# A change to a kernel

A Trainium2 kernel in Tile for eight cores. Each change is traced through the code before it is run; then its result is given, and at the end why.

## The inputs

From the reference program:

~~~python
D_MODEL = 1024
BATCH = 1
SEQ = 512
DEPTH = 2
N_MIXERS = 2
D_FF = ((8 * D_MODEL // 3 + 127) // 128) * 128
HALF_STEP = 0.5
RMS_EPS = 1e-6
MASK_VALUE = -1e30
NSA_HEAD_DIM = 64
NSA_HEADS = D_MODEL // NSA_HEAD_DIM
NSA_KV_HEADS = NSA_HEADS // 4
NSA_GROUP = NSA_HEADS // NSA_KV_HEADS
CMP_BLOCK = 32
CMP_STRIDE = 16
CMP_HIDDEN = NSA_HEAD_DIM
SEL_BLOCK = 64
N_SELECT = 16
WINDOW = 512
Q_BLOCK = 32
FORCED_SCORE = 1e4
NSA_IN = NSA_HEADS * NSA_HEAD_DIM + 6 * NSA_KV_HEADS * NSA_HEAD_DIM + 3 * NSA_HEADS
RWKV_HEAD_DIM = 64
RWKV_HEADS = D_MODEL // RWKV_HEAD_DIM
DECAY_LORA = max(32, int(round(1.8 * D_MODEL ** 0.5 / 32)) * 32)
AAA_LORA = max(32, int(round(1.8 * D_MODEL ** 0.5 / 32)) * 32)
GATE_LORA = max(32, int(round(0.6 * D_MODEL ** 0.8 / 32)) * 32)
GN_EPS = 64e-5
RWKV_IN = 3 * D_MODEL + DECAY_LORA + AAA_LORA + GATE_LORA
kernel_name = 'hybrid_nsa_rwkv7_macaron_sandwich'
_first_inputs = setup_float32
_narrow_inputs = setup_float32
~~~

## The kernel

This version passes the check below. Parts that the changes do not touch are left out, as marked.

~~~python
import math
import ml_dtypes
import numpy as np
import concourse.bass as bass
import concourse.tile as tile
from concourse import mybir
ACT = mybir.ActivationFunctionType
ALU = mybir.AluOpType
AX = mybir.AxisListType
BF = mybir.dt.bfloat16
F32 = mybir.dt.float32
NEG = -1e30
S = 512
HT = 256
NCH = S // HT
J = HT // 8
NP = HT // 128
FS = 352
MT = [(0, 128), (128, 128), (256, 96)]
RMS_EPS = 1e-6
GN_EPS = 64e-5
LN2 = math.log(2.0)
# ... lines 23 to 40 left out
LIMIT = [2, 2, 2, 2, 2, 2]
def _bf(a):
    return np.ascontiguousarray(np.asarray(a, np.float32).astype(ml_dtypes.bfloat16))
def _constants():
# ... lines 45 to 58 left out
    blk = (r[:, None] // 16 == r[None, :] // 16).astype(np.float32)
    both = lambda m: np.concatenate([m, m], 0)
    scan = np.ones((128, HT), np.float32)
    scan[:, ::64] = 0.0
# ... lines 63 to 77 left out
    def krows(p, branch):
        rows = np.zeros((9, len(p)), np.float32)
        rows[branch] = 1.0
        for j in range(3):
            rows[3 + 2 * j] = (p // 256) * 256
            rows[4 + 2 * j] = p % 256
        return rows
# ... lines 85 to 97 left out
def kernel(tc: tile.TileContext, ins: dict, outs: list) -> None:
# ... lines 99 to 104 left out
    GR = [list(range(8))]
    pid = nc.partition_id()
    out = outs[0]
    V, A, T = nc.vector, nc.scalar, nc.tensor
    from contextlib import ExitStack
    with ExitStack() as es:
        pool = es.enter_context(tc.sbuf_pool(name="keep", bufs=1))
        work = es.enter_context(tc.sbuf_pool(name="work", bufs=2))
        psum = es.enter_context(tc.psum_pool(name="psum", bufs=1))
        def keep(name, shape, dt=BF):
            return pool.tile(shape, dt, name=name)
        def wk(tag, shape, dt=BF, bufs=2):
            return work.tile(shape, dt, name=tag, tag=tag, bufs=bufs)
        def ps(shape, dt=F32):
            return psum.tile(shape, dt, name="ps", tag="ps", bufs=5)
        warm = psum.tile([128, 512], F32, name="warm", tag="warm", bufs=1)
        def keep_warm(us):
            for _ in range(int(us / 0.131)):
                T.matmul(warm[:, 0:256], ident, first[:, 0:256], start=True, stop=True)
        def px(shape, dt=F32):
            return psum.tile(shape, dt, name="px", tag="px", bufs=2)
        A.preload_act_table_set("natural_log_exp_and_others")
        ld = nc.sync.dma_start
        tasks, clock, srcs, ready_flags, done_states = [], [0.0], {}, set(), []
        def add_task(gen, ready, prio, done):
            tasks.append([ready, prio, gen, done])
        wr = keep("wr", [128, 8, 3 * 128 + 288])
        xs = wr[:].rearrange("p k f -> p (k f)")[0:64, 1024:2048]
        RW = 3 * 128 + 288
        wr2 = keep("wr2", [128, 8, RW])
        xa = [wr2[:].rearrange("p k f -> p (k f)")[:, 1024 * t:1024 * t + 1024] for t in range(4)]
        for t in range(4):
            ld(out=xa[t], in_=ins["x"][0, 128 * t:128 * t + 128, :])
        first = keep("first", [128, 256])
        grow = keep("grow", [12, 1024])
        nc.scalar.dma_start(out=first[:], in_=first_d[:, :])
        GI = {}
        gains = ["ffn1_norm_pre", "ffn1_norm_post", "mix_norm_pre", "mix_norm_post", "ffn2_norm_pre", "ffn2_norm_post"]
        for n, k in enumerate(gains):
            for l in range(2):
# ... lines 145 to 149 left out
        def paced(inst):
            if gates:
                tc.add_manual_dep(inst.ins, gates[-1].name,
                                  mybir.DependencyInfo(mybir.DependencyClass.Sync, mybir.DependencyReason.DATA),
                                  reason="paced load")
        def load_gu(l, w, half):
            if half == 0:
                wgu[l, w] = pool.tile([128, 8, 2 * FS], BF, name=f"wgu{l}{w}", tag=f"wgu{w}", bufs=1)
            src = ins[f"ffn{w}_w_gu"][l]
            paced(ld(out=wgu[l, w][:, :, half * FS:(half + 1) * FS],
                     in_=src[:, bass.ds(pid * FS + half * 2816, FS)].rearrange("(k p) f -> p k f", p=128)))
        def load_dn(l, w):
            wdn[l, w] = pool.tile([128, 3, 1024], BF, name=f"wdn{l}{w}", tag=f"wdn{w}", bufs=1)
            src = ins[f"ffn{w}_w_down"][l]
            paced(ld(out=wdn[l, w][:, 0:2, :], in_=src[0:256, :].rearrange("(m p) d -> p m d", p=128)))
            paced(ld(out=wdn[l, w][0:96, 2, :], in_=src[256:352, :]))
        def queue_ffn(l, w):
            queue.append(lambda: load_gu(l, w, 0))
            queue.append(lambda: load_gu(l, w, 1))
            queue.append(lambda: load_dn(l, w))
        load_gu(0, 1, 0)
        load_gu(0, 1, 1)
        load_dn(0, 1)
        for n in range(1, 6):
            ld(out=grow[2 * n:2 * n + 2, :], in_=ins[gains[n]][:, :])
        for c in range(NCH):
            ld(out=xs[J * c:J * c + J], in_=ins["x"][0, bass.ds(pid * J + c * HT, J), :])
        big = keep("big", [128, big_np.shape[1]])
        ld(out=big[:], in_=big_d[:, :])
        def con(n):
            o, w = off[n]
            return big[:, o:o + w]
        ident = first[:, 0:128]
        mean1024 = first[:, 128:256]
        NW = 128 + 6 * 64 + 6
        wn = pool.tile([128, 8, NW], BF, name="wn", tag="wn", bufs=1)
# ... lines 186 to 192 left out
        wck = pool.tile([128, 32, 128], BF, name="wck", tag="wck", bufs=1)
# ... lines 194 to 202 left out
        ld(out=per[:, 64:128], in_=ins["nsa_pe_v"][0])
        kaug = [keep(f"kaug{b}", [73, 32 if b == 0 else S]) for b in range(3)]
        for b in range(3):
            w = kaug[b].shape[1]
            ld(out=kaug[b][64:73, :], in_=kaug_d[b, :, 0:w])
        qaug = [keep(f"qaug{c}", [73, 2, HT]) for c in range(NCH)]
        for c in range(NCH):
            ld(out=qaug[c][64:73, :, :],
               in_=qrows_d[bass.ds(pid * 9, 9), :].rearrange("r (h q) -> r h q", h=2))
        wno = keep("wno", [128, 1024])
        ld(out=wno[:], in_=ins["nsa_w_out"][0])
        queue_ffn(0, 2)
        rin = ins["rwkv_w_in"][0]
# ... lines 216 to 219 left out
        RI = {}
        for n, k in enumerate(["rwkv_w0", "rwkv_a0", "rwkv_k_k", "rwkv_k_a", "rwkv_gn_w", "rwkv_gn_b", "rwkv_r_k"]):
            RI[k] = n
        wro = keep("wro", [128, 1024])
        def load_rkv():
            for j in range(3):
                paced(ld(out=wr[:, :, 128 * j:128 * j + 128],
                         in_=rin[:, bass.ds(pid * 128 + 1024 * j, 128)].rearrange("(k p) f -> p k f", p=128)))
        def load_lora():
            paced(ld(out=wr[:, :, 384:672], in_=rin[:, 3072:3360].rearrange("(k p) f -> p k f", p=128)))
            paced(ld(out=mu[:], in_=ins["rwkv_mu"][0]))
            for k in list(RI)[:6]:
                paced(ld(out=rrow[RI[k]:RI[k] + 1, :], in_=ins[k][:, :]))
            paced(ld(out=rrow[6:7, :], in_=ins["rwkv_r_k"][0].rearrange("h n -> (h n)").unsqueeze(0)))
        def load_rest():
            paced(ld(out=wl2[0:64, :], in_=ins["rwkv_w_w2"][0]))
            paced(ld(out=wl2[64:128, :], in_=ins["rwkv_w_a2"][0]))
            paced(ld(out=wg2[:, 0, :], in_=ins["rwkv_w_g2"][0, 0:128, :]))
            paced(ld(out=wg2[0:32, 1, :], in_=ins["rwkv_w_g2"][0, 128:160, :]))
            paced(ld(out=wro[:], in_=ins["rwkv_w_out"][0]))
            add_task(rwkv_prepare(), 20.0, (0, 0), lambda: ready_flags.add("rwkv"))
        queue += [load_rkv, load_lora, load_rest]
        queue_ffn(1, 1)
        queue_ffn(1, 2)
        agb = [keep(f"agb{c}", [128, 8, 8 * J]) for c in range(NCH)]
        a2d = [keep(f"a2d{c}", [128, 8, 8 * J]) for c in range(NCH)]
        NSEM = 2 * NCH * 6
        cc = es.enter_context(tc.collective(
            replica_groups=GR, shared_outs=[t[:] for t in agb + a2d], sems=NSEM))
        sem_i = [0]
        def next_sem():
            sem_i[0] += 1
            return cc.sems[sem_i[0] - 1]
        def bc_tok(g):
            return g.unsqueeze(2).to_broadcast([128, 8, J])
        def v3(t):
            return t.rearrange("p (d j) -> p d j", j=J)
# ... lines 257 to 260 left out
        V.tensor_copy(gt[:, :, 0:2], pg[:])
        hres = [None] * NCH
        uc = keep("uc", [128, 8, S + 1])
        def first_norm(t):
            sq = wr[:].rearrange("p k f -> p (k f)")[:, 0:1024]
            ss = wk("x_ss", [128, 1], F32, bufs=4)
            A.activation(sq, xa[t], ACT.Square, accum_out=ss[:])
            A.activation(ss[:], ss[:], ACT.Ln, bias=RMS_EPS, scale=1.0 / 1024)
            A.activation(ss[:], ss[:], ACT.Exp, scale=-0.5)
            dg = wk("x_d", [128, 128], BF)
            V.tensor_scalar(dg[:], ident, ss[:], None, op0=ALU.mult)
            yield 0.0, 0.8
            g = gt[:, :, GI["ffn1_norm_pre", 0]]
            for half in range(2):
                pu = ps([128, 4, 128])
                ks = slice(4 * half, 4 * half + 4)
                for d in range(4 * half, 4 * half + 4):
                    T.matmul(pu[:, d % 4, :], xa[t][:, 128 * d:128 * d + 128], dg[:], start=True, stop=True)
                V.tensor_tensor(uc[:, ks, 1 + 128 * t:129 + 128 * t], pu[:],
                                g[:, ks].unsqueeze(2).to_broadcast([128, 4, 128]), op=ALU.mult)
            yield 1.2, 0.5
        def own_x():
            pt = px([128, 8, 64], BF)
            for d in range(8):
                T.transpose(pt[:, d, :], xs[:, 128 * d:128 * d + 128], ident[0:64, 0:64])
            for c in range(NCH):
                h = wk(f"h{c}", [128, HT], F32)
                V.tensor_copy(v3(h[:]), pt[:, :, J * c:J * c + J])
                hres[c] = h
            pgr = px([128, 8, 12], BF)
            for d in range(8):
                T.transpose(pgr[:, d, :], grow[0:12, 128 * d:128 * d + 128], ident[0:12, 0:12])
            V.tensor_copy(gt[:, :, 2:12], pgr[:, :, 2:12])
            for w in range(2):
                for l in range(2):
                    i = GI[f"ffn{w + 1}_norm_post", l]
                    V.tensor_scalar(ghalf[:, :, 2 * w + l:2 * w + l + 1], gt[:, :, i:i + 1], 0.5, None, op0=ALU.mult)
        ghalf = keep("ghalf", [128, 8, 4], F32)
        def gain(k, l):
            if k.startswith("ffn") and k.endswith("post"):
                w = 0 if k.startswith("ffn1") else 1
                return ghalf[:, :, 2 * w + l]
            return gt[:, :, GI[k, l]]
        def rstd_of(sq, tag):
            pm = px([128, J])
            for d in range(8):
                T.matmul(pm[:], mean1024, sq[:, J * d:J * d + J], start=d == 0, stop=d == 7)
            ln = wk("ln" + tag, [128, J], F32)
            A.activation(ln[:], pm[:], ACT.Ln, bias=RMS_EPS)
            rs = wk("rs" + tag, [128, J], F32)
            A.activation(rs[:], ln[:], ACT.Exp, scale=-0.5)
            return rs[:].unsqueeze(1).to_broadcast([128, 8, J])
# ... lines 313 to 325 left out
        def a2a_send(c, src):
            sem = next_sem()
            inc = cc.remote_dma_broadcast_einops(a2d[c][:], src[:], remote_sem=sem, rearrange="R p S f -> S p R f")
            cc.wait_inc(sem, inc, acquire=[a2d[c][:]])
# ... lines 330 to 346 left out
        def final_send(c):
            hb = wk(f"hb{c}", [128, HT], BF, bufs=1)
            G = HT // 128
# ... lines 350 to 364 left out
        def uview(c, k, first=False):
            if first:
                return uc[:, k, 1 + HT * c:1 + HT * (c + 1)]
            return agb[c][:, :, J * k:J * k + J]
        evac_i = [0]
        def evac(o, i, scale=None):
            evac_i[0] += 1
            if evac_i[0] % 2:
                if scale is None:
                    A.copy(o, i)
                else:
                    A.mul(o, i, scale)
            else:
                if scale is None:
                    V.tensor_copy(o, i)
                else:
                    V.tensor_scalar(o, i, scale, None, op0=ALU.mult)
        def project_out(c, pieces):
            src = wk(f"a2s{c}", [128, 8, HT], BF, bufs=1)
            sv = src[:].rearrange("p s (d j) -> p d s j", j=J)
            nb = 512 // HT
            ws = [pieces(d) for d in range(8)]
            banks = [ps([128, nb, HT]) for _ in range(8 // nb)]
            order = [range(len(ws[0]) - 1), [len(ws[0]) - 1]] if len(ws[0]) > 1 else [[0]]
            for part in order:
                for d in range(8):
                    for n in part:
                        T.matmul(banks[d // nb][:, d % nb, :], ws[d][n][0], ws[d][n][1], start=n == 0 and d % nb == 0,
                                 stop=n == len(ws[0]) - 1 and d % nb == nb - 1)
                    if part[-1] == len(ws[0]) - 1 and d % nb == nb - 1:
                        for i in range(nb):
                            evac(sv[:, d - nb + 1 + i], banks[d // nb][:, i, :].rearrange("p (s j) -> p s j", j=J))
            return src
        def ffn(l, w, c):
            W, D = wgu[l, w], wdn[l, w]
            hT = wk("hT", [128, 3, HT], BF, bufs=2)
            for m, (o, sz) in enumerate(MT):
                p = ps([128, 2, HT])
                for half in range(2):
                    for k in range(8):
                        T.matmul(p[:sz, half, :], W[:, k, half * FS + o:half * FS + o + sz], uview(c, k, l == 0 and w == 1),
                                 start=k == 0, stop=k == 7)
                    if half == 0:
                        yield 1.05, 0.0
                e = wk("ffe", [128, HT], BF, bufs=2)
                A.activation(e[:sz], p[:sz, 0, :], ACT.Exp, scale=-1.0)
                V.tensor_scalar(e[:sz], e[:sz], 1e18, None, op0=ALU.min)
                q = wk("ffl", [128, HT], F32, bufs=2)
                A.activation(q[:sz], e[:sz], ACT.Ln, bias=1.0)
                s = wk("ffs", [128, HT], BF, bufs=2)
                A.activation(s[:sz], q[:sz], ACT.Exp, scale=-1.0)
                g = wk("ffg", [128, HT], BF, bufs=2)
                V.tensor_tensor(g[:sz], p[:sz, 0, :], s[:sz], op=ALU.mult)
                V.tensor_tensor(hT[:sz, m, :], p[:sz, 1, :], g[:sz], op=ALU.mult)
                yield 1.05, 0.0 if m < 2 else 0.6
            srcs[c] = project_out(c, lambda d: [(D[:sz, m, 128 * d:128 * d + 128], hT[:sz, m, :])
                                                for m, (o, sz) in enumerate(MT)])
            yield 3.3, 1.2
        kcvc = keep("kcvc", [128, S])
        hid = keep("hid", [128, 32])
        vcmps = [keep(f"vcmp{c}", [32, 65]) for c in range(NCH)]
        vsel = [keep(f"vsel{b}", [128, 4, 65]) for b in range(2)]
        ngate = keep("gates", [128, 4, 6], F32)
        pbias = keep("pbias", [128, 2], F32)
        validf = keep("validf", [128, 2], F32)
        def nsa_prepare():
            for c in range(NCH):
                nc.gpsimd.memset(vcmps[c][:, 64:65], 1.0)
            for b in range(2):
                nc.gpsimd.memset(vsel[b][:, :, 64:65], 1.0)
            V.tensor_copy(validf[:], con("valid"))
            pp = px([128, 32], BF)
            T.transpose(pp[:], per[:], ident[0:32, 0:32])
            pet = keep("pet", [128, 32])
            V.tensor_copy(pet[:], pp[:])
            pb = px([128, 1])
            for i in range(32):
                T.matmul(pb[:], wck[:, i, :], pet[:, i:i + 1], start=i == 0, stop=i == 31)
            V.tensor_copy(pbias[:, 0:1], pb[:])
            V.tensor_scalar(pbias[:, 1:2], pb[:], -1.0, None, op0=ALU.mult)
        def nsa(c):
            q = qaug[c]
            lo = c * HT
            def proj(col, dst):
                for k in range(8):
                    T.matmul(dst, wn[:, k, col:col + 128], uview(c, k), start=k == 0, stop=k == 7)
            pq = ps([128, HT])
            proj(0, pq[:])
            A.mul(q[0:64, 0, :], pq[0:64, :], 0.125)
            V.tensor_scalar(q[0:64, 1, :], pq[64:128, :], 0.125, None, op0=ALU.mult)
            pk = ps([128, HT])
            proj(128, pk[:])
            A.copy(kaug[1][0:64, lo:lo + HT], pk[0:64, :])
            V.tensor_copy(kaug[2][0:64, lo:lo + HT], pk[64:128, :])
            pc = ps([128, HT])
            proj(256, pc[:])
            evac(kcvc[:, lo:lo + HT], pc[:])
            yield 1.6, 0.0
            V.tensor_copy(uc[:, :, 1 + lo:1 + lo + HT].rearrange("p k (r j) -> p k r j", j=J),
                          agb[c][:].rearrange("p r (k j) -> p k r j", j=J))
            for tt in range(2):
                kb = 2 * c + tt
                pv = ps([128, 134])
                for k in range(8):
                    T.matmul(pv[:], uc[:, k, 1 + lo + 128 * tt:129 + lo + 128 * tt], wn[:, k, 384:518], start=k == 0, stop=k == 7)
                evac(vsel[0][:, kb, 0:64], pv[:, 0:64])
                evac(vsel[1][:, kb, 0:64], pv[:, 64:128])
                ge = wk("ge", [128, 6], F32)
                A.activation(ge[:], pv[:, 128:134], ACT.Exp, scale=-1.0)
                V.tensor_scalar(ge[:], ge[:], 1.0, None, op0=ALU.add)
                V.reciprocal(ngate[:, kb, :], ge[:])
            yield 1.2, 0.0
            vcmp = vcmps[c]
            n0, n1 = max(16 * c - 1, 0), 16 * c + 15
# ... lines 479 to 525 left out
            for kb in range(2 * c + 2):
                q0 = 128 if kb == 2 * c + 1 else 0
                for b in (1, 2):
                    p2 = ps([128, 2, HT])
                    diag = kb >= 2 * c
                    T.matmul(p2[:, :, q0:HT], kaug[b][:, 128 * kb:128 * kb + 128], q[:, :, q0:HT],
                             start=True, stop=not diag)
                    if diag:
                        d0 = 128 * (kb - 2 * c)
# ... lines 535 to 539 left out
            yield 0.5 + 0.6 * (2 * c + 2), 0.8
            oT = wk("oT", [128, HT])
            o1s = []
            for qt in range(2):
# ... lines 544 to 553 left out
                V.tensor_tensor(sc[:], sc[:], ngate[:, qg, :].rearrange("p (h b) -> p h b", b=3), op=ALU.mult)
                if qg == 0:
                    V.tensor_tensor(sc[:, :, 0], sc[:, :, 0], validf[:], op=ALU.mult)
                og = wk("og", [128, 2, 3, 64], BF, bufs=1)
                V.tensor_tensor(og[:], po[:, :, :, 0:64], sc[:].unsqueeze(3).to_broadcast([128, 2, 3, 64]), op=ALU.mult)
                o1 = wk("o1", [128, 2, 64], BF)
                V.tensor_tensor(o1[:], og[:, :, 0, :], og[:, :, 1, :], op=ALU.add)
                V.tensor_tensor(o1[:], o1[:], og[:, :, 2, :], op=ALU.add)
                o1s.append(o1)
                yield 0.35 * (qg + 1), 0.0
            yield 0.0, 1.7
            for qt in range(2):
                pt2 = ps([128, 128], BF)
                T.transpose(pt2[:], o1s[qt][:].rearrange("p h d -> p (h d)"), ident)
                evac(oT[:, 128 * qt:128 * qt + 128], pt2[:])
            yield 0.2, 0.4
            srcs[c] = project_out(c, lambda d: [(wno[:, 128 * d:128 * d + 128], oT[:])])
            yield 0.6, 0.9
        rv = keep("rv", [128, 10], F32)
        Sst = {}
        def rwkv_prepare():
            pg2 = px([128, 8, 18], BF)
            nc.gpsimd.memset(uc[:, :, 0:1], 0.0)
            for d in range(8):
                T.transpose(pg2[:, d, 0:6], mu[:, 128 * d:128 * d + 128], ident[0:6, 0:6])
            V.tensor_copy(gt[:, :, 12:18], pg2[:, :, 0:6])
            cols = [(0, 128, 0), (128, 128, 1), (256, 128, 2), (384, 64, 3), (448, 64, 4), (512, 160, 5)]
            mub = keep("mub", [128, 8, 6])
            V.tensor_copy(mub[:], pg2[:, :, 0:6])
            for o, w, j in cols:
                for k in range(0, 8, 4):
                    yield 0.0, 1.5
                    V.tensor_tensor(wr2[:, k:k + 4, o:o + w], wr[:, k:k + 4, o:o + w],
# ... lines 587 to 590 left out
            pr = px([128, 7], BF)
            T.transpose(pr[:], rrow[:], ident[0:7, 0:7])
            V.tensor_copy(rv[:, 0:7], pr[:])
            V.tensor_scalar(rv[:, 7:8], rv[:, 0:1], -1.0, None, op0=ALU.mult)
            V.tensor_scalar(rv[:, 8:9], rv[:, 1:2], -1.0, None, op0=ALU.mult)
            V.tensor_scalar(rv[:, 9:10], rv[:, 3:4], -1.0, 1.0, op0=ALU.mult, op1=ALU.add)
            s32 = wk("s32", [128, 64], F32)
            sb = wk("sb", [128, 64], BF, bufs=6)
            nc.gpsimd.memset(s32[:], 0.0)
            nc.gpsimd.memset(sb[:], 0.0)
            Sst[0] = (s32, sb)
        def rwkv(c):
            lo = c * HT
            col = lambda k: rv[:, RI[k]:RI[k] + 1]
            V.tensor_copy(uc[:, :, 1 + lo:1 + lo + HT].rearrange("p k (r j) -> p k r j", j=J),
                          agb[c][:].rearrange("p r (k j) -> p k r j", j=J))
            yield 0.0, 0.4
            def proj(o, w, dst):
                for k in range(8):
                    T.matmul(dst, wr[:, k, o:o + w], uc[:, k, 1 + lo:1 + lo + HT], start=k == 0, stop=False)
                    T.matmul(dst, wr2[:, k, o:o + w], uc[:, k, lo:lo + HT], start=False, stop=k == 7)
            def f32(n, bufs=2):
                return wk("rw_" + n, [128, HT], F32, bufs=bufs)
            def b16(n, bufs=2):
                return wk("rw_" + n, [128, HT], BF, bufs=bufs)
            def sigmoid(dst, src, e, l, scale=1.0, bias=None, mul=1.0, rows=slice(0, 128)):
                if bias is None:
                    A.activation(e[rows], src, ACT.Exp, scale=-scale)
                else:
                    A.activation(e[rows], src, ACT.Exp, scale=-scale, bias=bias)
                V.tensor_scalar(e[rows], e[rows], 1e18, None, op0=ALU.min)
                A.activation(l[rows], e[rows], ACT.Ln, bias=1.0)
                A.activation(dst, l[rows], ACT.Exp, scale=-1.0, bias=math.log(mul))
            pwa = ps([128, HT])
            proj(384, 128, pwa[:])
            e0, l0 = f32("e", 2), f32("l", 2)
            th = b16("th")
            sigmoid(th[0:64], pwa[0:64, :], e0, l0, scale=2.0, mul=2.0, rows=slice(0, 64))
            V.tensor_scalar(th[0:64], th[0:64], -1.0, None, op0=ALU.add)
            V.tensor_copy(th[64:128], pwa[64:128, :])
            pkk = ps([128, HT])
            proj(128, 128, pkk[:])
            k32 = wk(f"pr2{c + 1}", [128, HT], F32, bufs=1)
            A.copy(k32[:], pkk[:])
            ksq = b16("ksq")
            A.activation(ksq[:], pkk[:], ACT.Square, scale=col("rwkv_k_k"))
            yield 4.2, 0.0
            prr = ps([128, HT])
            proj(0, 128, prr[:])
            r32 = wk(f"pr3{c + 1}", [128, HT], F32, bufs=1)
            A.copy(r32[:], prr[:])
            pv = ps([128, HT])
            proj(256, 128, pv[:])
            vT = b16("vT")
            V.tensor_copy(vT[:], pv[:])
            yield 4.2, 0.0
            pss = ps([128, HT])
            T.matmul(pss[:], con("bones"), ksq[:], start=True, stop=True)
            ssm = f32("ssm", 1)
            V.tensor_scalar(ssm[:], pss[:], 1e-24, None, op0=ALU.max)
            A.activation(ssm[:], ssm[:], ACT.Ln, scale=float(2 ** 20))
            rn = f32("rn")
            A.activation(rn[:], ssm[:], ACT.Exp, scale=-0.5, bias=10 * LN2)
            pw = ps([128, HT])
            T.matmul(pw[:], wl2[0:64, :], th[0:64], start=True, stop=True)
            pa = ps([128, HT])
            T.matmul(pa[:], wl2[64:128, :], th[64:128], start=True, stop=True)
            lw = f32("lw")
            e1, l1 = f32("e", 2), f32("l", 2)
            sigmoid(lw[:], pw[:], e1, l1, bias=rv[:, 7:8], mul=math.exp(-0.5))
            a32 = f32("a32")
            e2, l2 = f32("e", 2), f32("l", 2)
            sigmoid(a32[:], pa[:], e2, l2, bias=rv[:, 8:9])
            yield 0.6, 0.0
            pg1 = ps([128, HT])
            proj(512, 128, pg1[:])
            pg2 = ps([32, HT])
            proj(640, 32, pg2[:])
            gh = wk("rw_gh", [128, 2, HT], BF, bufs=2)
            e3, l3 = f32("e", 2), f32("l", 2)
            sigmoid(gh[:, 0, :], pg1[:], e3, l3)
            e4, l4 = f32("e", 2), f32("l", 2)
            sigmoid(gh[0:32, 1, :], pg2[:], e4, l4, rows=slice(0, 32))
            yield 4.2, 0.0
            kk = f32("kk", 1)
            V.scalar_tensor_tensor(kk[:], k32[:], col("rwkv_k_k"), rn[:], op0=ALU.mult, op1=ALU.mult)
            km = f32("km", 1)
            V.tensor_scalar(km[:], a32[:], col("rwkv_k_a"), rv[:, 9:10], op0=ALU.mult, op1=ALU.add)
            V.tensor_tensor(km[:], km[:], k32[:], op=ALU.mult)
            cum = f32("cum", 1)
            V.tensor_tensor_scan(cum[:], con("scan"), lw[:], 0.0, op0=ALU.mult, op1=ALU.add)
            P = wk(f"pr0{c + 1}", [128, HT], F32, bufs=1)
            A.activation(P[:], cum[:], ACT.Exp, scale=-1.0)
            Pi = f32("Pi", 1)
            A.activation(Pi[:], cum[:], ACT.Exp)
            pm = f32("pm", 1)
            V.tensor_tensor(pm[:], cum[:], lw[:], op=ALU.subtract)
            A.activation(pm[:], pm[:], ACT.Exp, scale=-1.0)
            aT, bT, kT, rT = b16("aT"), b16("bT"), b16("kT"), b16("rT")
            V.tensor_tensor(aT[:], kk[:], pm[:], op=ALU.mult)
# ... lines 691 to 715 left out
            combos = [(pr, p, h) for pr in range(NP) for p in range(2) for h in range(2)]
            hs = lambda h: slice(64 * h, 64 * h + 64)
            def chan(x, pr, p, h):
                return x[hs(h), 128 * pr + 64 * p:128 * pr + 64 * p + 64]
            def outer(x, y):
                banks = [ps([128, NP, 64]) for _ in range(2)]
                for pr, p, h in combos:
                    T.matmul(banks[h][hs(p), pr, :], chan(x, pr, p, h), chan(y, pr, p, h), start=True, stop=True)
                return banks
            mat_store = (pool.tile([128, 4096], BF, name="rw_mat0", tag="wn", bufs=1) if c == 0 else
                         pool.tile([128, 4096], BF, name="rw_mat1", tag="wck", bufs=1))
            mat_at = [0]
            def matrix(n):
                i = mat_at[0]
                mat_at[0] += 1
                if i >= 16:
                    return wk("rw_" + n, [128, NP, 2, 64])[:]
                return mat_store[:, 256 * i:256 * i + 256].rearrange("p (a b c) -> p a b c", a=NP, b=2)
            def mb(n):
                return con(n).unsqueeze(1).to_broadcast([128, 2 * NP, 64])
            def m4(t):
                return t.rearrange("p a b c -> p (a b) c")
            def masked(banks, n, mask):
                o = matrix(n)
                for h in range(2):
                    V.tensor_tensor(o[:, :, h, :], banks[h][:], con(mask).unsqueeze(1).to_broadcast([128, NP, 64]), op=ALU.mult)
                return o
            def by_parity():
                return [ps([128, NP, 64]) for _ in range(2)]
            def pview(t):
                return t[:].rearrange("q (r p t) -> q r p t", r=NP, p=2)
            def prod(x, y, width=64):
                pmat = ps([128, NP, 2, width])
                for pr, p, h in combos:
                    T.matmul(pmat[hs(p), pr, h, :], x[hs(p), pr, h, :], y[hs(p), pr, h, :], start=True, stop=True)
                return pmat
            def mat(n, pmat, eng):
                o = matrix(n)
                if eng == "a":
                    A.copy(m4(o), m4(pmat[:]))
                else:
                    V.tensor_copy(m4(o), m4(pmat[:]))
                return o
            def plus(n, pmat, z):
                o = matrix(n)
                V.tensor_tensor(m4(o), m4(pmat[:]), m4(z), op=ALU.add)
                return o
            pT = outer(aT, bT)
            Td = masked(pT, "Td", "m_td")
            To = masked(pT, "To", "m_to")
            TdT = masked(outer(bT, aT), "TdT", "m_tdt")
            Z1 = matrix("Z1")
            V.tensor_tensor(m4(Z1), mb("eye64"), m4(TdT), op=ALU.subtract)
            yield 0.8, 0.9
            T2 = mat("T2", prod(TdT, Td), "a")
            T2T = mat("T2T", prod(Td, TdT), "v")
            MTm = masked(outer(kT, aT), "MT", "m_su")
            yield 1.0, 0.5
            Z2 = plus("Z2", prod(T2, Z1), Z1)
            T4 = mat("T4", prod(T2T, T2), "a")
            T4T = mat("T4T", prod(T2, T2T), "v")
            BTm = masked(outer(bT, rT), "BT", "m_iu")
            yield 1.2, 0.5
            T8 = mat("T8", prod(T4T, T4), "a")
            Z3 = plus("Z3", prod(T4, Z2), Z2)
            KTm = masked(outer(kT, rT), "KT", "m_iu")
            yield 1.0, 0.5
            Z4 = plus("Z4", prod(T8, Z3), Z3)
            yield 0.4, 0.4
            E = mat("E", prod(Z4, To), "a")
            ET = mat("ET", prod(To, Z4), "v")
            R = wk("rw_Ra", [128, NP, 2, 128])
            pmv = ps([128, NP, 2, 64])
            for pr, p, h in combos:
                T.matmul(pmv[hs(p), pr, h, :], MTm[hs(p), pr, h, :], tok[hs(p), pr, 3, hs(h)], start=True, stop=True)
            for pr in range(NP):
                V.tensor_copy(R[:, pr, :, 0:64], tok[:, pr, 0, :].rearrange("p (h d) -> p h d", h=2))
            A.copy(R[:, :, :, 64:128].rearrange("p a b c -> p (a b) c"), m4(pmv[:]))
            yield 1.0, 0.5
            E2T = mat("E2T", prod(E, ET), "v")
            R1 = wk("rw_Rb", [128, NP, 2, 128])
            A.copy(m4(R1[:]), m4(prod(Z4, R, 128)[:]))
            yield 1.0, 0.5
            R2 = wk("rw_Ra", [128, NP, 2, 128])
            V.tensor_tensor(m4(R2[:]), m4(prod(E2T, R1, 128)[:]), m4(R1[:]), op=ALU.add)
            yield 0.5, 0.45
            Rn = wk("rw_Rb", [128, NP, 2, 128])
            V.tensor_tensor(m4(Rn[:]), m4(prod(ET, R2, 128)[:]), m4(R2[:]), op=ALU.subtract)
            yield 0.5, 0.45
            prp = by_parity()
            for pr, p, h in combos:
                T.matmul(prp[p][hs(h), pr, :], Rn[hs(p), pr, h, 0:64], BTm[hs(p), pr, h, :], start=True, stop=True)
            rp = b16("rp")
            for p in range(2):
                V.tensor_tensor(pview(rp)[:, :, p, :], prp[p][:], pview(rT)[:, :, p, :], op=ALU.add)
            pnt = by_parity()
            for pr, p, h in combos:
                T.matmul(pnt[p][hs(h), pr, :], Rn[hs(p), pr, h, 0:64], tok[hs(p), pr, 1, hs(h)], start=True, stop=True)
            G = b16("G")
            for p in range(2):
                A.copy(pview(G)[:, :, p, :], pnt[p][:])
            phh = by_parity()
            for pr, p, h in combos:
                T.matmul(phh[p][hs(h), pr, :], tok[hs(p), pr, 2, hs(h)], tok[hs(p), pr, 3, hs(h)], start=True, stop=False)
                T.matmul(phh[p][hs(h), pr, :], tok[hs(p), pr, 1, hs(h)], Rn[hs(p), pr, h, 64:128], start=False, stop=True)
            HP = f32("HP")
            for n in range(2 * NP):
                V.tensor_scalar(HP[:, 64 * n:64 * n + 64], phh[n % 2][:, n // 2, :], P[:, 64 * n + 63:64 * n + 64], None, op0=ALU.mult)
            py = by_parity()
            for pr, p, h in combos:
                T.matmul(py[p][hs(h), pr, :], tok[hs(p), pr, 3, hs(h)], KTm[hs(p), pr, h, :], start=True, stop=False)
                T.matmul(py[p][hs(h), pr, :], Rn[hs(p), pr, h, 64:128], BTm[hs(p), pr, h, :], start=False, stop=True)
            y0 = f32("a32")
            for p in range(2):
                A.copy(pview(y0)[:, :, p, :], py[p][:])
            yield 1.6, 0.6
            while len(done_states) < c:
                yield 0.0, 0.5
            s32, sb = Sst[0]
            states = []
            for n in range(2 * NP):
                pl = P[:, 64 * n + 63:64 * n + 64]
                states.append(sb)
                x = wk("rw_x", [128, 64], F32)
                V.scalar_tensor_tensor(x[:], s32[:], pl, HP[:, 64 * n:64 * n + 64], op0=ALU.mult, op1=ALU.add)
                pst = ps([128, 64])
                for h in range(2):
                    T.matmul(pst[hs(h), :], G[hs(h), 64 * n:64 * n + 64], sb[hs(h), :], start=True, stop=True)
                nb = wk("sb", [128, 64], BF, bufs=6)
                V.scalar_tensor_tensor(nb[:], pst[:], pl, x[:], op0=ALU.mult, op1=ALU.add)
                ns = wk("s32", [128, 64], F32)
                V.scalar_tensor_tensor(ns[:], pst[:], pl, x[:], op0=ALU.mult, op1=ALU.add)
                s32, sb = ns, nb
                yield 0.2, 0.5
            Sst[0] = (s32, sb)
            done_states.append(c)
            py2 = ps([128, HT])
            for pr, p, h in combos:
                T.matmul(chan(py2, pr, p, h), states[2 * pr + p][hs(h), :], chan(rp, pr, p, h), start=True, stop=True)
            yb = b16("yb")
            V.tensor_tensor(yb[:], py2[:], y0[:], op=ALU.add)
            yield 0.4, 0.4
            pmn = ps([128, HT])
            T.matmul(pmn[:], con("bmean"), yb[:], start=True, stop=True)
            yc = b16("yc")
            V.tensor_tensor(yc[:], yb[:], pmn[:], op=ALU.subtract)
            ysq = b16("ysq")
            A.activation(ysq[:], yc[:], ACT.Square)
            yield 0.2, 0.7
            pvr = ps([128, HT])
            T.matmul(pvr[:], con("bmean"), ysq[:], start=True, stop=True)
            lv = f32("lv", 1)
            A.activation(lv[:], pvr[:], ACT.Ln, bias=GN_EPS)
            A.activation(lv[:], lv[:], ACT.Exp, scale=-0.5)
            V.tensor_tensor(lv[:], lv[:], yc[:], op=ALU.mult)
            V.scalar_tensor_tensor(lv[:], lv[:], col("rwkv_gn_w"), bon[:], op0=ALU.mult, op1=ALU.add)
            z = b16("z")
            V.scalar_tensor_tensor(z[:], lv[:], col("rwkv_gn_b"), gg[:], op0=ALU.add, op1=ALU.mult)
            yield 0.2, 1.7
            srcs[c] = project_out(c, lambda d: [(wro[:, 128 * d:128 * d + 128], z[:])])
            yield 1.2, 0.9
        steps = []
        for l in range(2):
            steps.append((lambda c, l=l: ffn(l, 1, c), ("ffn1_norm_post", l), ("mix_norm_pre", l)))
            steps.append((nsa if l == 0 else rwkv, ("mix_norm_post", l), ("ffn2_norm_pre", l)))
            steps.append((lambda c, l=l: ffn(l, 2, c), ("ffn2_norm_post", l),
                          ("ffn1_norm_pre", 1) if l == 0 else None))
        def compute(n, c):
            if n == 0:
                yield from first_norm(2 * c)
                yield from first_norm(2 * c + 1)
                if c == 1:
                    own_x()
            pop_loads(max(0, len(queue) - [12, 12, 9, 3, 3, 0][n]))
            if n == 1 and c == 0:
                nsa_prepare()
                yield 1.0, 0.0
            if n == 4:
                while "rwkv" not in ready_flags:
                    yield 0.0, 0.5
            yield from steps[n][0](c)
        def norms(n, c):
            _, gp, gn = steps[n]
            yield from reduce_and_norm(c, gain(*gp))
            if gn is None:
                yield from final_send(c)
            else:
                yield from prenorm_send(c, gain(*gn))
        def after_norm(n, c):
            if len(queue) > 3:
                pop_loads(min(3 if (n, c) == (1, 1) else 2, len(queue) - 3))
            elif (n, c) >= (2, 1):
                pop_loads(2)
            if n < 5:
                waiting[n + 1].append((c, clock[0] + 2.3))
                admit(n + 1)
        def pop_loads(count):
            for _ in range(min(count, len(queue))):
                queue.pop(0)()
        def after_compute(n, c):
            a2a_send(c, srcs.pop(c))
            add_task(norms(n, c), clock[0] + 2.3, (-1, n, c), lambda: after_norm(n, c))
            running[n] -= 1
            admit(n)
        def admit(n):
            while waiting[n] and running[n] < LIMIT[n]:
                c, ready = waiting[n].pop(0)
                running[n] += 1
                add_task(compute(n, c), ready, (n, c, 0), lambda c=c: after_compute(n, c))
        waiting = [[] for _ in range(6)]
        running = [0] * 6
        with tc.manual_schedule(engines={mybir.EngineType.PE, mybir.EngineType.Pool}):
            waiting[0] = [(c, 0.0) for c in range(NCH)]
            admit(0)
            while tasks:
                now = [x for x in tasks if x[0] <= clock[0]]
                if not now:
                    ready = min(x[0] for x in tasks)
                    keep_warm(0.85 * (ready - clock[0]))
                    clock[0] = ready
                    continue
                x = min(now, key=lambda x: x[1])
                try:
                    w, lat = next(x[2])
                    clock[0] += w
                    x[0] = clock[0] + lat
                except StopIteration:
                    tasks.remove(x)
                    x[3]()
~~~

## The check

Each version is built for the chip and then run in the instruction-level simulator with its race detector on. The run must end, and the outputs must be finite and agree with the reference within bounds. A version can fail by a data race, a semaphore race, a deadlock, NaN or inf, wrong values, a read of memory that it has not written, or a refusal by the build. The simulator fills memory that was never written with NaN and refuses most reads of bytes that still belong to an earlier tile. Tile gives a tile its slot at its first write; tiles of one tag take their slots in the order in which the code first writes them, while other ready work may be reordered; a deadlock over slots is found when the kernel is built.

## Change 1, to the kernel above

~~~diff
--- before.py
+++ after.py
@@ -125,7 +125,7 @@
             return psum.tile(shape, dt, name="px", tag="px", bufs=2)
         A.preload_act_table_set("natural_log_exp_and_others")
         ld = nc.sync.dma_start
-        tasks, clock, srcs, ready_flags, done_states = [], [0.0], {}, set(), []
+        hold, tasks, clock, srcs, ready_flags, done_states = [None], [], [0.0], {}, set(), []
         def add_task(gen, ready, prio, done):
             tasks.append([ready, prio, gen, done])
         wr = keep("wr", [128, 8, 3 * 128 + 288])
@@ -388,6 +388,9 @@
             order = [range(len(ws[0]) - 1), [len(ws[0]) - 1]] if len(ws[0]) > 1 else [[0]]
             for part in order:
                 for d in range(8):
+                    if part[0] or d == 4:
+                        if d % 4 == 0:
+                            yield 0.131 * 4 * len(order[0]), 0.0, True
                     for n in part:
                         T.matmul(banks[d // nb][:, d % nb, :], ws[d][n][0], ws[d][n][1], start=n == 0 and d % nb == 0,
                                  stop=n == len(ws[0]) - 1 and d % nb == nb - 1)
@@ -417,9 +420,9 @@
                 V.tensor_tensor(g[:sz], p[:sz, 0, :], s[:sz], op=ALU.mult)
                 V.tensor_tensor(hT[:sz, m, :], p[:sz, 1, :], g[:sz], op=ALU.mult)
                 yield 1.05, 0.0 if m < 2 else 0.6
-            srcs[c] = project_out(c, lambda d: [(D[:sz, m, 128 * d:128 * d + 128], hT[:sz, m, :])
+            srcs[c] = yield from project_out(c, lambda d: [(D[:sz, m, 128 * d:128 * d + 128], hT[:sz, m, :])
                                                 for m, (o, sz) in enumerate(MT)])
-            yield 3.3, 1.2
+            yield 0.6, 1.2
         kcvc = keep("kcvc", [128, S])
         hid = keep("hid", [128, 32])
         vcmps = [keep(f"vcmp{c}", [32, 65]) for c in range(NCH)]
@@ -448,18 +451,20 @@
             def proj(col, dst):
                 for k in range(8):
                     T.matmul(dst, wn[:, k, col:col + 128], uview(c, k), start=k == 0, stop=k == 7)
+                    if k % 4 == 3:
+                        yield 0.52, 0.0
             pq = ps([128, HT])
-            proj(0, pq[:])
+            yield from proj(0, pq[:])
             A.mul(q[0:64, 0, :], pq[0:64, :], 0.125)
             V.tensor_scalar(q[0:64, 1, :], pq[64:128, :], 0.125, None, op0=ALU.mult)
             pk = ps([128, HT])
-            proj(128, pk[:])
+            yield from proj(128, pk[:])
             A.copy(kaug[1][0:64, lo:lo + HT], pk[0:64, :])
             V.tensor_copy(kaug[2][0:64, lo:lo + HT], pk[64:128, :])
             pc = ps([128, HT])
-            proj(256, pc[:])
+            yield from proj(256, pc[:])
             evac(kcvc[:, lo:lo + HT], pc[:])
-            yield 1.6, 0.0
+            yield 0.0, 0.0
             V.tensor_copy(uc[:, :, 1 + lo:1 + lo + HT].rearrange("p k (r j) -> p k r j", j=J),
                           agb[c][:].rearrange("p r (k j) -> p k r j", j=J))
             for tt in range(2):
@@ -567,7 +572,7 @@
                 T.transpose(pt2[:], o1s[qt][:].rearrange("p h d -> p (h d)"), ident)
                 evac(oT[:, 128 * qt:128 * qt + 128], pt2[:])
             yield 0.2, 0.4
-            srcs[c] = project_out(c, lambda d: [(wno[:, 128 * d:128 * d + 128], oT[:])])
+            srcs[c] = yield from project_out(c, lambda d: [(wno[:, 128 * d:128 * d + 128], oT[:])])
             yield 0.6, 0.9
         rv = keep("rv", [128, 10], F32)
         Sst = {}
@@ -604,11 +609,13 @@
             col = lambda k: rv[:, RI[k]:RI[k] + 1]
             V.tensor_copy(uc[:, :, 1 + lo:1 + lo + HT].rearrange("p k (r j) -> p k r j", j=J),
                           agb[c][:].rearrange("p r (k j) -> p k r j", j=J))
-            yield 0.0, 0.4
+            yield 0.0, 0.56
             def proj(o, w, dst):
                 for k in range(8):
                     T.matmul(dst, wr[:, k, o:o + w], uc[:, k, 1 + lo:1 + lo + HT], start=k == 0, stop=False)
                     T.matmul(dst, wr2[:, k, o:o + w], uc[:, k, lo:lo + HT], start=False, stop=k == 7)
+                    if k % 2:
+                        yield 0.52, 0.0
             def f32(n, bufs=2):
                 return wk("rw_" + n, [128, HT], F32, bufs=bufs)
             def b16(n, bufs=2):
@@ -622,28 +629,28 @@
                 A.activation(l[rows], e[rows], ACT.Ln, bias=1.0)
                 A.activation(dst, l[rows], ACT.Exp, scale=-1.0, bias=math.log(mul))
             pwa = ps([128, HT])
-            proj(384, 128, pwa[:])
+            yield from proj(384, 128, pwa[:])
             e0, l0 = f32("e", 2), f32("l", 2)
             th = b16("th")
             sigmoid(th[0:64], pwa[0:64, :], e0, l0, scale=2.0, mul=2.0, rows=slice(0, 64))
             V.tensor_scalar(th[0:64], th[0:64], -1.0, None, op0=ALU.add)
             V.tensor_copy(th[64:128], pwa[64:128, :])
             pkk = ps([128, HT])
-            proj(128, 128, pkk[:])
+            yield from proj(128, 128, pkk[:])
             k32 = wk(f"pr2{c + 1}", [128, HT], F32, bufs=1)
             A.copy(k32[:], pkk[:])
             ksq = b16("ksq")
             A.activation(ksq[:], pkk[:], ACT.Square, scale=col("rwkv_k_k"))
-            yield 4.2, 0.0
+            yield 0.0, 0.0
             prr = ps([128, HT])
-            proj(0, 128, prr[:])
+            yield from proj(0, 128, prr[:])
             r32 = wk(f"pr3{c + 1}", [128, HT], F32, bufs=1)
             A.copy(r32[:], prr[:])
             pv = ps([128, HT])
-            proj(256, 128, pv[:])
+            yield from proj(256, 128, pv[:])
             vT = b16("vT")
             V.tensor_copy(vT[:], pv[:])
-            yield 4.2, 0.0
+            yield 0.0, 0.0
             pss = ps([128, HT])
             T.matmul(pss[:], con("bones"), ksq[:], start=True, stop=True)
             ssm = f32("ssm", 1)
@@ -663,15 +670,15 @@
             sigmoid(a32[:], pa[:], e2, l2, bias=rv[:, 8:9])
             yield 0.6, 0.0
             pg1 = ps([128, HT])
-            proj(512, 128, pg1[:])
+            yield from proj(512, 128, pg1[:])
             pg2 = ps([32, HT])
-            proj(640, 32, pg2[:])
+            yield from proj(640, 32, pg2[:])
             gh = wk("rw_gh", [128, 2, HT], BF, bufs=2)
             e3, l3 = f32("e", 2), f32("l", 2)
             sigmoid(gh[:, 0, :], pg1[:], e3, l3)
             e4, l4 = f32("e", 2), f32("l", 2)
             sigmoid(gh[0:32, 1, :], pg2[:], e4, l4, rows=slice(0, 32))
-            yield 4.2, 0.0
+            yield 0.0, 0.0
             kk = f32("kk", 1)
             V.scalar_tensor_tensor(kk[:], k32[:], col("rwkv_k_k"), rn[:], op0=ALU.mult, op1=ALU.mult)
             km = f32("km", 1)
@@ -766,22 +773,22 @@
             TdT = masked(outer(bT, aT), "TdT", "m_tdt")
             Z1 = matrix("Z1")
             V.tensor_tensor(m4(Z1), mb("eye64"), m4(TdT), op=ALU.subtract)
-            yield 0.8, 0.9
+            yield 0.8, 1.26
             T2 = mat("T2", prod(TdT, Td), "a")
             T2T = mat("T2T", prod(Td, TdT), "v")
             MTm = masked(outer(kT, aT), "MT", "m_su")
-            yield 1.0, 0.5
+            yield 1.0, 0.7
             Z2 = plus("Z2", prod(T2, Z1), Z1)
             T4 = mat("T4", prod(T2T, T2), "a")
             T4T = mat("T4T", prod(T2, T2T), "v")
             BTm = masked(outer(bT, rT), "BT", "m_iu")
-            yield 1.2, 0.5
+            yield 1.2, 0.7
             T8 = mat("T8", prod(T4T, T4), "a")
             Z3 = plus("Z3", prod(T4, Z2), Z2)
             KTm = masked(outer(kT, rT), "KT", "m_iu")
-            yield 1.0, 0.5
+            yield 1.0, 0.7
             Z4 = plus("Z4", prod(T8, Z3), Z3)
-            yield 0.4, 0.4
+            yield 0.4, 0.56
             E = mat("E", prod(Z4, To), "a")
             ET = mat("ET", prod(To, Z4), "v")
             R = wk("rw_Ra", [128, NP, 2, 128])
@@ -791,17 +798,17 @@
             for pr in range(NP):
                 V.tensor_copy(R[:, pr, :, 0:64], tok[:, pr, 0, :].rearrange("p (h d) -> p h d", h=2))
             A.copy(R[:, :, :, 64:128].rearrange("p a b c -> p (a b) c"), m4(pmv[:]))
-            yield 1.0, 0.5
+            yield 1.0, 0.7
             E2T = mat("E2T", prod(E, ET), "v")
             R1 = wk("rw_Rb", [128, NP, 2, 128])
             A.copy(m4(R1[:]), m4(prod(Z4, R, 128)[:]))
-            yield 1.0, 0.5
+            yield 1.0, 0.7
             R2 = wk("rw_Ra", [128, NP, 2, 128])
             V.tensor_tensor(m4(R2[:]), m4(prod(E2T, R1, 128)[:]), m4(R1[:]), op=ALU.add)
-            yield 0.5, 0.45
+            yield 0.5, 0.63
             Rn = wk("rw_Rb", [128, NP, 2, 128])
             V.tensor_tensor(m4(Rn[:]), m4(prod(ET, R2, 128)[:]), m4(R2[:]), op=ALU.subtract)
-            yield 0.5, 0.45
+            yield 0.5, 0.63
             prp = by_parity()
             for pr, p, h in combos:
                 T.matmul(prp[p][hs(h), pr, :], Rn[hs(p), pr, h, 0:64], BTm[hs(p), pr, h, :], start=True, stop=True)
@@ -828,9 +835,9 @@
             y0 = f32("a32")
             for p in range(2):
                 A.copy(pview(y0)[:, :, p, :], py[p][:])
-            yield 1.6, 0.6
+            yield 1.6, 0.84
             while len(done_states) < c:
-                yield 0.0, 0.5
+                yield 0.0, 0.7
             s32, sb = Sst[0]
             states = []
             for n in range(2 * NP):
@@ -846,7 +853,7 @@
                 ns = wk("s32", [128, 64], F32)
                 V.scalar_tensor_tensor(ns[:], pst[:], pl, x[:], op0=ALU.mult, op1=ALU.add)
                 s32, sb = ns, nb
-                yield 0.2, 0.5
+                yield 0.2, 0.7
             Sst[0] = (s32, sb)
             done_states.append(c)
             py2 = ps([128, HT])
@@ -854,14 +861,14 @@
                 T.matmul(chan(py2, pr, p, h), states[2 * pr + p][hs(h), :], chan(rp, pr, p, h), start=True, stop=True)
             yb = b16("yb")
             V.tensor_tensor(yb[:], py2[:], y0[:], op=ALU.add)
-            yield 0.4, 0.4
+            yield 0.4, 0.56
             pmn = ps([128, HT])
             T.matmul(pmn[:], con("bmean"), yb[:], start=True, stop=True)
             yc = b16("yc")
             V.tensor_tensor(yc[:], yb[:], pmn[:], op=ALU.subtract)
             ysq = b16("ysq")
             A.activation(ysq[:], yc[:], ACT.Square)
-            yield 0.2, 0.7
+            yield 0.2, 0.98
             pvr = ps([128, HT])
             T.matmul(pvr[:], con("bmean"), ysq[:], start=True, stop=True)
             lv = f32("lv", 1)
@@ -872,8 +879,8 @@
             z = b16("z")
             V.scalar_tensor_tensor(z[:], lv[:], col("rwkv_gn_b"), gg[:], op0=ALU.add, op1=ALU.mult)
             yield 0.2, 1.7
-            srcs[c] = project_out(c, lambda d: [(wro[:, 128 * d:128 * d + 128], z[:])])
-            yield 1.2, 0.9
+            srcs[c] = yield from project_out(c, lambda d: [(wro[:, 128 * d:128 * d + 128], z[:])])
+            yield 1.2, 1.26
         steps = []
         for l in range(2):
             steps.append((lambda c, l=l: ffn(l, 1, c), ("ffn1_norm_post", l), ("mix_norm_pre", l)))
@@ -884,8 +891,6 @@
             if n == 0:
                 yield from first_norm(2 * c)
                 yield from first_norm(2 * c + 1)
-                if c == 1:
-                    own_x()
             pop_loads(max(0, len(queue) - [12, 12, 9, 3, 3, 0][n]))
             if n == 1 and c == 0:
                 nsa_prepare()
@@ -914,6 +919,9 @@
                 queue.pop(0)()
         def after_compute(n, c):
             a2a_send(c, srcs.pop(c))
+            if n == 0 and c == 0:
+                own_x()
+                clock[0] += 1.2
             add_task(norms(n, c), clock[0] + 2.3, (-1, n, c), lambda: after_norm(n, c))
             running[n] -= 1
             admit(n)
@@ -925,7 +933,7 @@
         waiting = [[] for _ in range(6)]
         running = [0] * 6
         with tc.manual_schedule(engines={mybir.EngineType.PE, mybir.EngineType.Pool}):
-            waiting[0] = [(c, 0.0) for c in range(NCH)]
+            waiting[0] = [(c, 6.0 * c) for c in range(NCH)]
             admit(0)
             while tasks:
                 now = [x for x in tasks if x[0] <= clock[0]]
@@ -934,11 +942,16 @@
                     keep_warm(0.85 * (ready - clock[0]))
                     clock[0] = ready
                     continue
+                if hold[0] is not None:
+                    now = [x for x in now if x is hold[0] or x[1][0] < 0]
                 x = min(now, key=lambda x: x[1])
                 try:
-                    w, lat = next(x[2])
+                    w, lat, *held = next(x[2])
                     clock[0] += w
                     x[0] = clock[0] + lat
+                    if held or hold[0] is x:
+                        hold[0] = x if held else None
                 except StopIteration:
+                    hold[0] = None if hold[0] is x else hold[0]
                     tasks.remove(x)
                     x[3]()
~~~

### Trace

1. Hunks, in order.
- A list `hold = [None]` joins the scheduler state.
- `project_out` becomes a generator with held yields. It touches four `ps` banks (tag `ps`, `bufs=5`) and `a2s{c}`.
- `ffn`, `nsa` and `rwkv` take its result by `yield from`; ffn's closing cost falls from 3.3 to 0.6.
- `proj` in `nsa` (yield on `k % 4 == 3`) and in `rwkv` (yield on odd `k`) become generators, so a `ps` bank stays open over a yield.
- Latencies in `rwkv` are scaled up.
- `own_x()` moves from `compute(0, 1)` to `after_compute(0, 0)`. It touches `xs`, `grow`, `gt[:, :, 2:12]`, `ghalf`, `hres` and tag `px`.
- Chunk 1 becomes ready at 6.0.
- The loop unpacks `w, lat, *held`, filters `now` by `hold[0]`, and clears the hold.

2. Generator plumbing. Is any call left running nothing? `project_out` has three printed callers and all now use `yield from`; `return src` supplies the value. The three `proj` calls in `nsa` and five in `rwkv` (`pwa`, `pkk`, `prr`, `pv`, then `pg1` and `pg2`, six in all rather than five) are converted. Part of `nsa` is left out and is not guessed at. Two-element yields unpack to `held == []`.

3. Can the filtered `now` be empty, so that `min` raises? A held yield is `0.131 * 4 * len(order[0]), 0.0, True`, so `x[0] = clock[0]`. The clock never falls, so the holder stays in `now`. A norm task running meanwhile is not `hold[0]` and yields two values, so the hold is untouched. The caller's next plain yield, `0.6, 1.2` in `ffn`, makes `held` empty and clears it. The filter is never empty.

4. Loop of `project_out`. For `ffn`, `order = [range(2), [2]]`. Part 0 has `part[0] = 0`, so the only yield is at d=4, after banks 0 and 1 are written. Part 1 has `part[0] = 2`, with yields at d=0 and d=4. That is three yields of 1.048. Evacuation happens only in part 1, so all four banks are open together. For `nsa` and `rwkv`, `order = [[0]]`; there is one yield at d=4, and each bank is evacuated after its odd d. Start flags are unchanged: `n == 0 and d % nb == 0` clears the bank once, and the second half finds clear bits and overwrites, as the Trainium skill's PSUM page describes. Interleaved matmuls go to other banks, so their clears do not reach these partial sums.

5. Do PSUM slots run out on the manually ordered PE queue? NCH is 2, so at most two compute tasks live beside norms and `rwkv_prepare`. An `ffn` project_out takes 4; one open `p` or `pq` of the other chunk makes 5. At the 0.6 gap after ffn's m=2, chunk 0's nsa can run one 0.52 step and open `pq`. Then `ffn(0,1)` of chunk 1 takes four: 5 of 5, and it completes because its own evacuations need nothing from `pq`. The hold keeps the other compute from opening more. Visible norm code, `rstd_of`, uses `px`; the bodies of `reduce_and_norm`, `prenorm_send` and `final_send` are left out.

6. Worse case: in emission order `pg1` stays open during `proj(640, 32, pg2[:])`, since both sigmoids follow, so 2 are open at its yields. An `ffn` project_out in that window would make 6 open in emission order; but ScalarE is not in the manual order and can read `pg1` without any later PE work, so 5 of 5 are held at once. Can it occur? Rwkv chunk 1 has priority `(4,1,0)` and its proj yields have zero latency, so `ffn` n=5 chunk 0 at `(5,0,0)` never wins there. The other pairing is rwkv chunk 0 at `(4,0,0)` against ffn n=3 chunk 1 at `(3,1,0)`, which does win whenever ready.

7. Timing of that pairing. Chunk 0's ffn ends at T; its rwkv is ready after about 1.2 + 2.3 + norms + 2.3, some 9 to 10 µs. Chunk 1's ffn costs about 6.3 + 0.6 + 3.75, so it ends near T+10 and goes first by priority. Chunk 0 then needs four projections at 2.08 plus small steps, about 9 µs, before `pg1`, and some 11 µs before `pg2` opens. Chunk 1 must lag by that much more. An estimate for n=1 to n=3 gives no such lag, because lower n is always served first. The norm lengths are left out, so this is likely, not certain.

8. Rwkv chunk 0's chain interrupts chunk 1 while two banks are open, leaving 3. `outer` takes 2, then the next `outer` 2 more; the fourth waits for a `masked` read by the vector engine, which needs no later PE work. `prod` takes 1 each. `prp`, `pnt`, `phh`, `py` go two at a time, each evacuated by V or A from data already available. Its project_out evacuates each bank as it goes. Slots released out of order are reused from the pool's free slots, so no cycle forms. A strict rotation of slots would instead wait on `pg1`; that is the residual doubt.

9. `own_x` moved. Are its sources still intact? `xs` aliases `wr` columns 1024:2048, and `first_norm` scratch is columns 0:1024, disjoint. `load_rkv` overwrites `wr`, but it is the fourth printed entry in the queue. `compute` pops `len - 12`, zero for the twelve printed entries, at n=0 and n=1; `after_norm(0, 0)` pops two weights. Both follow `own_x`. Outside `own_x()` itself, the first readers of `hres`, `gt[:, :, 2:12]` and `ghalf` are `norms(0, c)`, added after `own_x()` for chunk 0 and later for chunk 1. `first_norm` needs only `gt[:, :, 0:2]`, written beforehand.

10. `first_norm(2)` and `(3)` for chunk 1 now run later. They write `wr` scratch and read `xa` in `wr2`. `load_rkv` is reached by the second `after_norm`, which needs chunk 1's n=0 norms, so chunk 1's scratch is finished. `wr2` is written by `rwkv_prepare`, queued by `load_rest`, later still.

11. Is `uc` or `agb` changed while a split `proj` reads it? `nsa` reads `agb[c]` before copying to `uc[:, :, 1 + lo:...]`. The next broadcast into `agb[c]` comes only after this chunk's own send and norms. Rwkv chunk 1 reads column 256, written by chunk 0's copy, which is admitted first. Chunk 1's copy writes 257 to 512, outside chunk 0's reads of 0 to 256.

12. SBUF tags. `rw_e`/`rw_l` uses are still created and consumed without a yield between the sigmoid lines. `th` and `ksq` have two buffers for two chunks. `a2s{c}` is per chunk. `rw_kk`, `rw_cum` and the others with one buffer sit where they did. `next_sem` draws are unchanged at two per chunk per step and follow one Python order on all cores.

13. Weighing: no certain fault. The riskiest access is the first write of the four project_out banks beside an open proj bank; `hold` plus `x[1][0] < 0` limits it to 4 + 1 = 5 slots, and the case of step 6 needs a lag that priorities make unlikely. The forecast is a pass, with a build-time slot deadlock as the main alternative.

Verdict before the run: it passes the check (chance of passing: 73 in 100).

### Result

The version passed the check.

## Why change 1 passed

A near version read memory that it had not written, or went out of bounds:

~~~text
concourse.bass_interp.WorkerFailure: Worker process crashed during simulation: 1 (exit code 1), 2 (exit code 1), 3 (exit code 1), 4 (exit code 1), 5 (exit code 1), 6 (exit code 1), 7 (exit code 1), 8 (exit code 1)
Worker 1 raised RuntimeError: Attempt to read data for sbuf tensor ghalf_209 (id: 34) accessed memory that's uninitialized
(The other workers' errors are in this exception's `raised`, and on stderr.)
~~~

From that version to this one:

~~~diff
--- before.py
+++ after.py
@@ -892,6 +892,4 @@
                 yield from first_norm(2 * c)
                 yield from first_norm(2 * c + 1)
-                if c == 1:
-                    own_x()
             pop_loads(max(0, len(queue) - [12, 12, 9, 3, 3, 0][n]))
             if n == 1 and c == 0:
@@ -922,4 +920,7 @@
         def after_compute(n, c):
             a2a_send(c, srcs.pop(c))
+            if n == 0 and c == 0:
+                own_x()
+                clock[0] += 1.2
             add_task(norms(n, c), clock[0] + 2.3, (-1, n, c), lambda: after_norm(n, c))
             running[n] -= 1
~~~

The easiest break was the moved `own_x()`. It is the printed code that writes `hres`, `gt[:, :, 2:12]` and `ghalf`, and `norms(0, 0)` needs the post-norm gain from `ghalf`. The deciding rule comes from the code: the scheduler emits tasks by modelled clock and priority, so a writer must be emitted before its reader. Here `own_x()` stands before `add_task(norms(n, c), ...)`.

The near version left it in `compute(0, 1)`, with chunk 1 ready at `6.0 * c`. By hand count, chunk 0's `ffn` holds the clock to 11.3, its `project_out` to 15.044, and its end comes at 16.844. `norms(0, 0)` is then ready at 19.144. Chunk 1's last `first_norm` step ends at 19.344 and returns only at 19.844. At 19.344 the norm task is the only one ready, so it starts before `own_x()`, and its priority of -1 keeps it ahead whenever it is ready. The message names `ghalf_209` as uninitialized. The exact reading instruction lies in left-out norm code, so it is likely the gain multiply.

Before the change both chunks were ready at 0.0, so chunk 1's `first_norm` steps filled chunk 0's early latency gaps and `own_x()` came at 12.7, in the 0.6 gap after chunk 0's last `ffn` block and before `norms(0, 0)` was added.

On a chip. No chip run of this version is shown, and a pass in the simulator leaves that open.

The trace in hindsight. The forecast was right. Step 9 decided it, with `own_x` placed before the norms are added, though it did not work out why the old place fails.

Step 5 is false in "can run one 0.52 step": `compute(1, 0)` first runs `nsa_prepare()` and yields `1.0, 0.0`, and by the same hand count it is ready only at 29.344, after chunk 1's 0.6 gap (28.094 to 28.694); from then the hold keeps it out, so no `pq` is open during chunk 1's `project_out`.

Step 10 holds, and with room to spare: by the same hand count, chunk 1's last write to the `wr` scratch is emitted at 18.044, before `norms(0, 0)` becomes ready at 20.344, so before any `after_norm` runs.

Steps 7 and 8 rested on estimates over left-out norm lengths and on slot reuse. The pass settles that no slot deadlock occurs in this build.

To carry over. When a change delays a task in a clock-driven emission order, recount when each higher-priority reader becomes ready, and check that setup code run inside the delayed task is still emitted before that reader.
